# A change to a kernel

A Trainium2 kernel in raw Bass. Each change is traced through the code before it is run; then its result is given, and at the end why.

## The inputs

From the reference program:

~~~python
D_MODEL = 1024
BATCH = 1
SEQ = 512
DEPTH = 1
DEC_BATCH = 8
DEC_SEQ = 1
PAST_LEN = 256
PAGE_SIZE = 128
BRANCH_W = 512
CONV_W = BRANCH_W
CONV_K = 3
SB_HEADS = 8
SB_HEAD_DIM = 64
SB_W = SB_HEADS * SB_HEAD_DIM
SB_BIAS_INIT = -6.0
X_HEADS = 4
X_HEAD_DIM = 128
X_W = X_HEADS * X_HEAD_DIM
N_MEM = 256
N_BRANCH = 3
Q_BLOCK = 128
N_GROUPS = 4
EXPERTS_PER_GROUP = 8
N_EXPERTS = N_GROUPS * EXPERTS_PER_GROUP
TOP_K = 2
D_EXPERT = 512
MOE_BLOCK = 128
EPS = 1e-6
SPLIT_SIZES = (CONV_W, CONV_W, CONV_W, SB_W, SB_W, SB_W, X_W, N_BRANCH * D_MODEL)
SPLIT_POINTS = tuple(int(i) for i in np.cumsum(SPLIT_SIZES)[:-1])
D_IN = sum(SPLIT_SIZES)
kernel_name = 'hybrid_conv_stickbreak_memxattn_hmoe_step'
~~~

The reference program's inputs, by name, type and shape:

~~~text
x_prompt: float32 [1, 512, 1024]
x_sample: float32 [8, 1, 1024]
mem_prompt: float32 [1, 256, 1024]
cache_k: float32 [20, 128, 8, 64]
cache_v: float32 [20, 128, 8, 64]
cache_mem_k: float32 [8, 256, 4, 128]
cache_mem_v: float32 [8, 256, 4, 128]
state_conv: float32 [8, 2, 512]
page_table: int32 [8, 2]
norm1: float32 [1024]
w_in: float32 [1024, 6656]
conv_w: float32 [3, 512]
sb_bias: float32 [8]
mem_norm: float32 [1024]
w_mem_kv: float32 [1024, 1024]
q_norm: float32 [128]
k_norm: float32 [128]
w_branch: float32 [3, 512, 1024]
w_o: float32 [1024, 1024]
norm2: float32 [1024]
w_group: float32 [1024, 4]
b_group: float32 [4]
w_router: float32 [1024, 32]
b_router: float32 [32]
w1: float32 [32, 1024, 512]
w3: float32 [32, 1024, 512]
w2: float32 [32, 512, 1024]
~~~

## The kernel

This version passes the check below. Parts that the changes do not touch are left out, as marked.

~~~python
from contextlib import ExitStack
import concourse.bass as bass
from concourse import mybir
F32 = mybir.dt.float32
F32R = mybir.dt.float32r
I32 = mybir.dt.int32
ALU = mybir.AluOpType
ACT = mybir.ActivationFunctionType
AX = mybir.AxisListType
P = 128
D = 1024
SEQ = 512
NB = 8
TOK = SEQ + NB
NT = SEQ // P + 1
HALF_TOK = TOK // 2
KD = D // P
W = 512
CW = W // P
HEADS, HD = 8, 64
# ... lines 21 to 26 left out
NE = NG * EPG
# ... lines 28 to 47 left out
SCORE_AT = (0, 512, 1024, 896)
SCORE_N = 1280
SUM_AT = (1536, 2048, 1280, 2432)
def build(nc, io):
    ctx = ExitStack()
    with ctx:
        start = -(-nc.sbuf_base // 64) * 64
        at = {}
        for name, size in (("x", 20480), ("xn", 33280), ("ws", 32768), ("ys", 24960), ("qk", 33280),
# ... lines 57 to 59 left out
        def place(name, region, offset, shape, dt=F32):
            return nc.alloc_sbuf_tensor_at(name, [P] + list(shape), dt, offset=at[region] + offset)
        used = [0]
        def misc(name, shape, dt=F32):
# ... lines 64 to 66 left out
            t = place(name, "misc", used[0], shape, dt)
            used[0] += -(-4 * n // 32) * 32
            assert used[0] <= 6144, used
            return t
        def sem(name):
            return ctx.enter_context(nc.semaphore(name))
        ident = misc("ident", [P])
# ... lines 74 to 79 stand in the diff
        conv_t = misc("conv_t", [CONV_K, CW])
        sbias_bc = misc("sbias_bc", [HEADS])
# ... lines 82 to 85 left out
        ss_mem = misc("ss_mem", [2])
        rs_mem = misc("rs_mem", [2])
# ... lines 88 to 95 left out
        xst_tmp = misc("xst_tmp", [KD, NB])
# ... lines 97 to 116 left out
        z_sp = place("z_sp", "x", 15360, [2, NB, HEADS])
# ... lines 118 to 124 left out
        xn_hi = place("xn_hi", "xn", 0, [KD, TOK], F32R)
        xn_lo = place("xn_lo", "xn", 16640, [KD, TOK], F32R)
# ... lines 127 to 129 left out
        proj = place("proj", "ys", 0, [IN_CHUNKS, TOK])
        w_o = place("w_o_sb", "qk", 0, [KD, D])
# ... lines 132 to 138 left out
        mk = place("mk", "t", 20480, [2, W])
# ... lines 140 to 144 left out
        z_sb = place("z_sb", "t", 8192, [2, SCORE_N])
        sp_sb = place("sp_sb", "t", 18432, [2, SCORE_N])
        gate_sb = place("gate_sb", "t", 32768, [2, TOK])
        merged = place("merged", "t", 36992, [KD, TOK])
        w_br = place("w_br", "t", 53632, [RING, CW, P])
        chunk = 4 * TOK
        qx_sq = place("qx_sq", "ys", U0 * chunk, [XH, TOK])
# ... lines 152 to 157 stand in the diff
        h_tok = place("h_tok", "ys", 0, [NT, D])
        norm2_bc = place("norm2_bc", "ys", 20480, [D])
        h_t = place("h_t", "xn", 0, [KD, TOK])
# ... lines 161 to 200 left out
        picked = route("picked", [NT + 1, NE])
# ... lines 202 to 220 left out
        logits_t = place("logits_t", "t", 32768, [TOK])
# ... lines 222 to 230 left out
        h_dram = nc.dram_tensor("h_dram", [TOK, D], F32, kind="Internal").ap()
        y_dram = nc.dram_tensor("y_dram", [SLOTS, D], F32, kind="Internal").ap()
        acc_all = ctx.enter_context(nc.psum_tensor("acc_all", [P, 8 * 512], F32))
        def bank(b, n=1):
            return acc_all[:, b * 512:(b + n) * 512]
# ... lines 236 to 243 left out
        consts = sem("consts")
        norm_ld, small_ld, mem_ld, wmem_ld, state_ld, page_ld = (sem(n) for n in (
# ... lines 246 to 262 stand in the diff
        cs_ps, cs_mx, cs_exp, cs_nrm, ct_ps, ct_sb, cy_ps, cy_sb = (sem(n) for n in (
# ... lines 264 to 269 stand in the diff
            "zm_ps", "zm_mx", "pm_exp", "pm_ok", "pmt_ps", "pmt_sb"))
# ... lines 271 to 277 stand in the diff
        wo_ld, x1_ld, route_ld, wo_ps, x1_ok = (sem(n) for n in ("wo_ld", "x1_ld", "route_ld", "wo_ps", "x1_ok"))
        part_ps, part_sb = sem("part_ps"), sem("part_sb")
        h_ok, ht_ps, ht_sb, h_st = (sem(n) for n in ("h_ok", "ht_ps", "ht_sb", "h_st"))
        lgt_ps, lgt_sb, lg_ps, lg_max, lg_exp, pick_ok, rank_ps, dest_ok, ids_ps, ids_ok, over_ok = (
            sem(n) for n in ("lgt_ps", "lgt_sb", "lg_ps", "lg_max", "lg_exp", "pick_ok", "rank_ps",
                             "dest_ok", "ids_ps", "ids_ok", "over_ok"))
        w13_ld, w2_ld = [sem(f"w13_ld{j}") for j in range(WS)], [sem(f"w2_ld{j}") for j in range(WS)]
        now_ok, xgt_ps, xgt_sb, up_ps, up_ok, upt_ps, sig_ok, half_ok, actt_ok, y2_ps, y2_sb = (sem(n) for n in (
            "now_ok", "xgt_ps", "xgt_sb", "up_ps", "up_ok", "upt_ps", "sig_ok", "half_ok", "actt_ok", "y2_ps", "y2_sb"))
        xg_ld = [sem(f"xg_ld{j}") for j in range(WS)]
        ydr_st, ys_ld, y_done = [sem(f"ydr_st{j}") for j in range(OUTS_KEPT)], [sem(f"ys_ld{t}") for t in range(NT)], sem("y_done")
# ... lines 289 to 291 left out
        def cols(b, first, n):
            return acc_all[:, b * 512 + first:b * 512 + first + n]
        MERGE_TILES = (0, NT - 1, 1, 2, 3)
        ZM_AT, PMT_AT, SUMS_AT = 0, 256, 0
        def cut(pool, h, tile, ready, fill, done):
            pool.wait_ge(ready, h + 1)
            for kb in range(4):
                v = tile[:, h % 2, SCORE_AT[kb]:SCORE_AT[kb] + P]
# ... lines 300 to 303 left out
        def _(sp):
# ... lines 305 to 334 left out
            for part in range(EXTRA * CAP // SEQ):
                at_row = NE * CAP + part * SEQ
                sp.dma_start(y_dram[at_row:at_row + SEQ, :], io["x_prompt"].rearrange("b s d -> (b s) d")).then_inc(fill_st, 16)
            def load_branch(n):
                sp.dma_start(w_br[:, n % RING, :, :], io["w_branch"][n]).then_inc(br_ld[n % RING], 16)
            for m in range(PART1, IN_CHUNKS):
                load_chunk(m + RING)
                if m == 20:
                    sp.wait_ge(tp_sb, JOB_V + NT)
                    for tt in range(NT - 1):
                        sp.dma_start(io["v_p"][tok(tt), :], v_tok[:, tt, :]).then_inc(mid_st, 16)
                    sp.dma_start(io["v_s"], v_s[0:NB, :]).then_inc(mid_st, 16)
                if m == 24:
                    sp.wait_ge(tp_sb, JOB_MP + 4)
                    sp.dma_start(io["mem_v"].rearrange("(t p) c -> p t c", p=P), mv[:, :, :]).then_inc(mid_st, 16)
                    for n in range(RING):
# ... lines 351 to 357 stand in the diff
                if tt < NT - 1:
                    sp.dma_start(io["k_p"][tok(tt), :], k_out[:, tt % 2, :]).then_inc(kout_st[tt % 2], 16)
                else:
                    sp.dma_start(io["k_s"], k_s[0:NB, :]).then_inc(mid_st, 16)
            sp.wait_ge(tp_sb, JOB_U + 1)
            sp.dma_start(io["conv_p"], conv_out[0:2, :]).then_inc(mid_st, 16)
            sp.dma_start(io["conv_s"][:, 1, :], conv_out[2:2 + NB, :]).then_inc(mid_st, 16)
# ... lines 365 to 372 left out
            sp.wait_ge(y_sb, HEADS)
# ... lines 374 to 382 left out
            sp.wait_ge(mid_st, MID_STORES)
            sp.dma_start(w1_sb[0][:, :, :], w1_d[0]).then_inc(w13_ld[0], 16)
            sp.dma_start(w3_sb[0][:, :, :], w3_d[0]).then_inc(w13_ld[0], 16)
            sp.wait_ge(mg_ok, GATES + 2)
# ... lines 387 to 419 left out
            sp.wait_ge(mid_st, MID_STORES)
            for tt in range(NT):
                sp.wait_ge(y_done, tt + 1)
                if tt < NT - 1:
                    sp.dma_start(io["y_p"][tok(tt), :], x1[:, tt, :]).then_inc(out_st, 16)
# ... lines 425 to 431 stand in the diff
        def _(pool):
            steps_done = [0]
            def link(ins):
                steps_done[0] += 1
                ins.then_inc(pool_step, 1)
                pool.wait_ge(pool_step, steps_done[0])
            pool.memset(ident[:, :], 0.0).then_inc(pool_step, 1)
            pool.memset(tri_from[:, :], 1.0).then_inc(pool_step, 1)
# ... lines 440 to 442 left out
            pool.affine_select(out=ident[:, :], in_=ident[:, :], compare_op=ALU.not_equal, fill=1.0, base=0,
                               pattern=[[-1, P]], channel_multiplier=1).then_inc(consts, 1)
            pool.affine_select(out=tri_from[:, :], in_=tri_from[:, :], compare_op=ALU.is_ge, fill=0.0, base=0,
                               pattern=[[-1, P]], channel_multiplier=1).then_inc(consts, 1)
            pool.affine_select(out=tri_before[:, :], in_=tri_before[:, :], compare_op=ALU.is_gt, fill=0.0, base=0,
                               pattern=[[1, P]], channel_multiplier=-1).then_inc(consts, 1)
            pool.memset(ones[:, :], 1.0).then_inc(consts, 1)
            pool.dma_start(page_i[:, :], io["page_table"].rearrange("b j -> (b j)").partition_broadcast(P)).then_inc(page_ld, 16)
            pool.iota(row_f[:, :], pattern=[[0, 1]], base=0, channel_multiplier=1,
                      allow_small_or_imprecise_dtypes=True).then_inc(consts, 1)
# ... lines 453 to 480 left out
            for j in range(2):
                pool.wait_ge(kout_st[j], 32)
            load_key(2)
            pool.wait_ge(mid_st, MID_STORES)
# ... lines 485 to 561 left out
        def _(pe):
            def turn(out, in_, k):
                return pe.transpose(out, in_, ident[0:k, 0:k])
            pe.wait_ge(consts, 5)
            pe.wait_ge(xn_ok, 1)
            for k in range(KD):
                mm = turn(cols(2, 384 + k * NB, NB), x_in[0:NB, NT - 1, k * P:(k + 1) * P], NB)
            mm.then_inc(xst_ps, 1)
            for tt in range(NT - 1):
                pe.wait_ge(xn_ok, tt + 2)
                for k in range(4):
                    mm = turn(bank(4 + k)[:, tok(tt)], x_in[:, tt, k * P:(k + 1) * P], P)
                    if tt == NT - 2:
                        mm.then_inc(xt_ps, 1)
            def three_products(slot, k, out):
                for w, x, first, last in ((w_hi, xn_hi, k == 0, False), (w_hi, xn_lo, False, False),
                                          (w_lo, xn_hi, False, k == KD - 1)):
# ... lines 579 to 582 left out
            def three_pass(slot, out):
                for k in range(KD):
# ... lines 585 to 593 stand in the diff
                    mm.then_inc(xt_ps, 1)
                three_products(0, k, acc_pair(0))
# ... lines 596 to 630 left out
            for m in range(PART1, IN_CHUNKS):
                project(m, m % RING)
                if m == 16:
                    pe.wait_ge(qxsq_ok, 1)
                    out = job_bank(JOB_QSS)
                    for tt in range(NT):
                        for h in range(XH):
                            mm = pe.matmul(out[0:rows(tt), tt * XH + h:tt * XH + h + 1], qx_sq[:, h, tok(tt)],
                                           ones[:, 0:1], start=True, stop=True)
                    mm.then_inc(tp_ps, 1)
                    pe.wait_ge(xn_ok, NT + 2)
                elif m in (17, 18):
                    turn_memory(2 * (m - 17))
                    turn_memory(2 * (m - 17) + 1)
                elif m == 19:
# ... lines 646 to 652 left out
                elif m in (20, 21, 22, 23):
# ... lines 654 to 657 left out
                elif m == 24:
# ... lines 659 to 661 left out
                elif m == 25:
                    for tt in range(3):
                        turn_tokens(JOB_K + tt, K0, tt)
                elif m == 26:
                    for tt in range(3, NT):
                        turn_tokens(JOB_K + tt, K0, tt)
                elif m == 27:
# ... lines 669 to 696 left out
            def cross_scores(u):
                h, part = divmod(u, 2)
# ... lines 699 to 704 left out
            def turn_probs(u):
                h, part = divmod(u, 2)
# ... lines 707 to 777 left out
            def scores(h):
# ... lines 779 to 781 left out
                for kb in range(4):
                    mm = pe.matmul(acc_all[:, SCORE_AT[kb]:SCORE_AT[kb] + SEQ - kb * P],
                                   proj[r:r + HD, K0 + c, kb * P:(kb + 1) * P], proj[r:r + HD, Q0 + c, kb * P:SEQ],
# ... lines 785 to 804 stand in the diff
                pe.wait_ge(a_ok, h + 1)
                if h >= 2:
                    pe.wait_ge(y_sb, h - 1)
                for kb in range(4):
                    mm = pe.matmul(bank(5)[r:r + HD, kb * P:SEQ], v_tok[:, kb, h * HD:(h + 1) * HD],
                                   a_sb[:, h % 2, SCORE_AT[kb]:SCORE_AT[kb] + SEQ - kb * P],
                                   start=(kb == 0), stop=(kb == 3), skip_group_check=True)
# ... lines 812 to 816 left out
            for h in range(HEADS):
# ... lines 818 to 826 left out
                if h + 1 < HEADS:
# ... lines 828 to 837 left out
                pe.wait_ge(gt_sb, n + 1)
                branch(n % RING, 1, acc_pair(6)).then_inc(br_ps, 1)
                if h == 0:
                    pe.wait_ge(zssp_ok, 1)
                    per = NB * HEADS
                    pe.matmul(cols(5, SUMS_AT, per), tri_from[:, :], z_sp[:, 0, :, :], start=True, stop=False,
                              skip_group_check=True)
                    pe.matmul(cols(5, SUMS_AT, per), ones[:, :], z_sp[:, 1, :, :], start=False, stop=True,
                              skip_group_check=True)
                    pe.matmul(cols(5, SUMS_AT + per, per), tri_from[:, :], z_sp[:, 1, :, :], start=True, stop=True,
                              skip_group_check=True).then_inc(ss_ps, 1)
                else:
                    if h == 1:
                        pe.wait_ge(ts_ok, 1)
                    elif h < 6:
# ... lines 853 to 856 left out
            values(HEADS - 1)
            pe.wait_ge(z_read, HEADS)
            pe.wait_ge(t_ok, HEADS)
            pe.wait_ge(y_sb, HEADS)
# ... lines 861 to 871 left out
            def merge_parts():
                for half in range(2):
                    for round_ in range(KD // PER):
                        for s in range(PER):
                            k = PER * round_ + s
                            mm = pe.matmul(bank(4 + half)[COLS * s:COLS * (s + 1), :], merged[:, k, TOK - COLS:TOK],
# ... lines 878 to 893 left out
            def turn_h(i):
                tt = MERGE_TILES[i]
                pe.wait_ge(h_ok, i + 1)
                for q in range(2):
                    n = 2 * i + q
                    if n >= 2:
                        pe.wait_ge(ht_sb, n - 1)
                    for kk in range(4):
                        k = 4 * q + kk
                        mm = turn(bank(4 + n % 2)[:, kk * rows(tt):(kk + 1) * rows(tt)],
                                  h_tok[0:rows(tt), tt, k * P:(k + 1) * P], rows(tt))
                    mm.then_inc(ht_ps, 1)
            def route_h(i):
                tt = MERGE_TILES[i]
                pe.wait_ge(ht_sb, 2 * i + 2)
                out = bank(6)[0:NR, tok(tt)] if tt < NT - 1 else bank(7)[0:NR, 0:NB]
                for k in range(KD):
                    mm = pe.matmul(out, w_r[:, k, :], h_t[:, k, tok(tt)], start=(k == 0), stop=(k == KD - 1))
                return mm
            pe.wait_ge(mg_ok, GATES + 2)
            merge_parts()
            for i in range(NT):
                merge_out(2 * i)
# ... lines 917 to 928 stand in the diff
            pe.wait_ge(lgt_sb, 2)
            pe.wait_ge(x1_ok, 2 * NT)
            for tt in range(NT):
                mm = turn(bank(0)[0:rows(tt), tt * NR:(tt + 1) * NR], logits_t[0:NR, tok(tt)], NR)
            mm.then_inc(lg_ps, 1)
            pe.wait_ge(pick_ok, 1)
            o = bank(1)[:, 0:(NT + 1) * NE]
            pe.matmul(o, tri_before[:, :], picked[:, :, :], start=True, stop=False, skip_group_check=True)
            for back in range(1, NT + 1):
                mm = pe.matmul(o[:, back * NE:], ones[:, :], picked[:, 0:NT + 1 - back, :], start=False, stop=(back == NT),
                               skip_group_check=True)
            mm.then_inc(rank_ps, 1)
            pe.wait_ge(dest_ok, 1)
            for q in range(2 * NT):
# ... lines 943 to 985 left out
        def _(act):
            steps_done = [0]
            def link(ins):
# ... lines 989 to 997 stand in the diff
                act.wait_ge(ms_ok, i + 1)
                act.activation(rs[0:n, t:t + 1], ss[0:n, t:t + 1], ACT.Sqrt).then_inc(sqrt_ok, 1)
            for i, t in enumerate(START_TILES):
                n = rows(t)
                act.wait_ge(x_ld[t], 16)
                if i >= 1:
                    act.wait_ge(sumsq_ok, i)
                act.activation(junk[0:n, :], x_in[0:n, t, :], ACT.Square, accum_out=ss[0:n, t:t + 1]).then_inc(sumsq_ok, 1)
# ... lines 1006 to 1012 left out
            def split(slot, loads):
                act.wait_ge(w_ld[slot], loads)
                act.activation(w_hi[:, slot, :, :], w_raw[:, slot, :, :], ACT.Copy).then_inc(split_hi, 1)
            def split_chunk(m):
                split(m % RING, 16 * (m // RING + 1))
            def copy_chunk(m, slot, place):
                act.wait_ge(w_used, m + 1)
# ... lines 1020 to 1026 stand in the diff
                act.wait_ge(xt_ps, k + 1)
                act.activation(xn_hi[:, k, 0:SEQ], bank(4 + k % 4), ACT.Copy, scale=norm1_t[:, k:k + 1]).then_inc(xt_hi, 1)
            split_chunk(2)
            split_chunk(3)
            for m in range(RING):
                copy_chunk(m, m, proj[:, FIRST + m, :])
                if m < 2:
                    act.wait_ge(mem_ld, 16)
                    act.wait_ge(sumsq_ok, NT + m)
                    act.activation(junk[:, :], mem_in[:, m, :], ACT.Square, accum_out=ss_mem[:, m:m + 1]).then_inc(sumsq_ok, 1)
                else:
                    if m == 2:
                        act.wait_ge(ms_ok, MS_MEM)
                        act.activation(rs_mem[:, :], ss_mem[:, :], ACT.Sqrt).then_inc(sqrt_ok, 1)
# ... lines 1041 to 1045 left out
            for m in range(PART1, IN_CHUNKS):
# ... lines 1047 to 1051 left out
                if m == 18:
                    act.wait_ge(ms_ok, MS_QX)
                    act.activation(rs_qx[:, :], ss_qx[:, :], ACT.Sqrt).then_inc(sqrt_ok, 1)
                copy_chunk(m, m % RING, proj[:, m - PART1, :])
                if m == 24:
                    act.wait_ge(ms_ok, MS_MK)
                    act.activation(rs_mk[:, :], ss_mk[:, :], ACT.Sqrt).then_inc(sqrt_ok, 1)
# ... lines 1059 to 1063 left out
            for n in range(KD):
# ... lines 1065 to 1070 left out
                u, h, part = n, n // 2, n % 2
# ... lines 1072 to 1079 left out
                if n % 2 == 0 and n >= 2:
                    act.wait_ge(cy_ps, n // 2)
                    act.activation(proj[:, B0 + n // 2 - 1, 0:SEQ], bank(7), ACT.Copy).then_inc(cy_sb, 1)
                act.wait_ge(ct_ps, u + 1)
                act.activation(prob_t[:, :, part * 2 * P:(part + 1) * 2 * P], bank(7).rearrange("p (t n) -> p t n", t=2),
                               ACT.Copy).then_inc(ct_sb, 1)
            act.wait_ge(cy_ps, XH)
            act.activation(proj[:, B0 + XH - 1, 0:SEQ], bank(7), ACT.Copy).then_inc(cy_sb, 1)
            def front(h):
                act.wait_ge(z_ps, h + 1)
                if h >= 2:
                    act.wait_ge(a_ok, h - 1)
                    act.wait_ge(s_ps, h - 1)
                else:
                    act.wait_ge(dot_ok, 2 * NB)
                act.activation(z_sb[:, h % 2, :], acc_all[:, 0:SCORE_N], ACT.Identity, bias=sbias_bc[:, h:h + 1],
                               scale=SB_SCALE)
                act.activation(sp_sb[:, h % 2, :], acc_all[:, 0:SCORE_N], ACT.Abs, bias=sbias_bc[:, h:h + 1],
                               scale=SB_SCALE).then_inc(z_read, 1)
                act.wait_ge(z_read, h + 1)
                link(act.activation(sp_sb[:, h % 2, :], sp_sb[:, h % 2, :], ACT.Exp, scale=-1.0))
                act.activation(sp_sb[:, h % 2, :], sp_sb[:, h % 2, :], ACT.Ln, bias=1.0).then_inc(ln_ok, 1)
# ... lines 1102 to 1105 left out
                act.activation(a_sb[:, h % 2, :], z_sb[:, h % 2, :], ACT.Exp).then_inc(a_ok, 1)
            def stick_out(h):
# ... lines 1108 to 1115 stand in the diff
            act.activation(z_abs[:, :, :, :], z_abs[:, :, :, :], ACT.Ln, bias=1.0).then_inc(zsln_ok, 1)
            for h in range(HEADS):
                n = KD + h
                split_chunk(IN_CHUNKS + n + 2)
                if h == 1:
                    act.wait_ge(ts_ok, 1)
                    act.activation(a_s[:, :, :, 0:HEADS].rearrange("p j b h -> p (j b) h"),
                                   zs[:, :, :, :].rearrange("p j b h -> p (j b) h"), ACT.Exp).then_inc(as_ok, 1)
                sigmoid(n, 6)
# ... lines 1125 to 1130 stand in the diff
            with act.Fori(0, KD // RING) as i:
                for j in range(RING):
# ... lines 1133 to 1143 left out
            act.activation(wo_part[:, :, :], bank(4, 2).rearrange("p (h n) -> p h n", h=2), ACT.Copy).then_inc(part_sb, 1)
            def copy_h(i):
                tt = MERGE_TILES[i]
                n = rows(tt)
                for q in range(2):
                    m = 2 * i + q
                    act.wait_ge(ht_ps, m + 1)
                    act.activation(h_t[:, 4 * q:4 * q + 4, tok(tt)],
                                   bank(4 + m % 2)[:, 0:4 * n].rearrange("p (k n) -> p k n", k=4), ACT.Copy).then_inc(ht_sb, 1)
            for i, tt in enumerate(MERGE_TILES):
                n = rows(tt)
                act.wait_ge(x1_ok, 2 * i + 2)
                act.wait_ge(sumsq_ok, NT + 2 + i)
                act.activation(junk2[0:n, :], x1[0:n, tt, :], ACT.Square, accum_out=ss2[0:n, tt:tt + 1]).then_inc(sumsq_ok, 1)
                act.wait_ge(ms_ok, MS_H + i)
# ... lines 1159 to 1167 stand in the diff
            act.activation(logits_t[0:NR, SEQ:TOK], bank(7)[0:NR, 0:NB], ACT.Copy).then_inc(lgt_sb, 1)
            act.wait_ge(lg_max, 1)
# ... lines 1170 to 1172 left out
            def block_act(slot, n, store, stored):
# ... lines 1174 to 1178 left out
                act.activation(y_out[:, slot, :], bank(7), ACT.Copy).then_inc(y2_sb, 1)
# ... lines 1180 to 1183 left out
            act.wait_ge(fill_st, 16 * (EXTRA * CAP // SEQ))
# ... lines 1185 to 1195 left out
        def _(dve):
            steps_done = [0]
            def link(ins):
                steps_done[0] += 1
# ... lines 1200 to 1206 stand in the diff
                dve.wait_ge(sumsq_ok, i + 1)
                dve.tensor_scalar(ss[0:n, t:t + 1], ss[0:n, t:t + 1], 1.0 / D, EPS, ALU.mult, ALU.add).then_inc(ms_ok, 1)
            mean_square(0)
            for i, t in enumerate(START_TILES):
# ... lines 1211 to 1213 left out
                dve.wait_ge(sqrt_ok, i + 1)
                link(dve.reciprocal(rs[0:n, t:t + 1], rs[0:n, t:t + 1]))
                dve.tensor_scalar(x_in[0:n, t, :], x_in[0:n, t, :], rs[0:n, t:t + 1], None, ALU.mult).then_inc(xn_ok, 1)
            def rest(slot, m):
                dve.wait_ge(split_hi, m + 1)
                dve.tensor_tensor(w_lo[:, slot, :, :], w_raw[:, slot, :, :], w_hi[:, slot, :, :].bitcast(F32),
                                  ALU.subtract).then_inc(split_lo, 1)
            def rest_chunk(m):
                rest(m % RING, m)
            dve.wait_ge(norm_ld, 16)
            dve.wait_ge(xst_ps, 1)
# ... lines 1225 to 1236 stand in the diff
            rest_chunk(3)
            dve.wait_ge(sumsq_ok, NT + 2)
            dve.tensor_scalar(ss_mem[:, :], ss_mem[:, :], 1.0 / D, EPS, ALU.mult, ALU.add).then_inc(ms_ok, 1)
            rest_chunk(4)
            dve.wait_ge(sqrt_ok, MS_MEM)
            link(dve.reciprocal(rs_mem[:, :], rs_mem[:, :]))
            rest_chunk(5)
            dve.wait_ge(page_ld, 16)
            dve.wait_ge(consts, 5)
# ... lines 1246 to 1253 left out
            for t in range(2):
                dve.tensor_scalar(mem_in[:, t, :], mem_in[:, t, :], rs_mem[:, t:t + 1], None, ALU.mult).then_inc(xn_ok, 1)
# ... lines 1256 to 1261 left out
            heads = mk[:, :, :].rearrange("p t (h d) -> p (t h) d", d=XD)
            dve.wait_ge(xt_ps, KD)
# ... lines 1264 to 1267 left out
            for m in range(PART1, IN_CHUNKS):
                rest_chunk(m + 2)
                if m == 16:
# ... lines 1271 to 1277 left out
                    dve.sem_inc(ms_ok, 1)
# ... lines 1279 to 1285 left out
                elif m == 19:
# ... lines 1287 to 1289 left out
                    dve.wait_ge(sqrt_ok, MS_QX)
# ... lines 1291 to 1295 left out
                elif m in (20, 21, 22, 23):
# ... lines 1297 to 1303 left out
                    if m == 23:
# ... lines 1305 to 1308 left out
                        dve.tensor_scalar(ss_mk[:, :], ss_mk[:, :], 1.0 / XD, EPS, ALU.mult, ALU.add).then_inc(ms_ok, 1)
# ... lines 1310 to 1316 left out
                elif m == 25:
                    dve.wait_ge(sqrt_ok, MS_MK)
# ... lines 1319 to 1322 left out
                if m in (25, 26):
                    for tt in (range(3) if m == 25 else range(3, NT)):
                        n = JOB_K + tt
                        if 2 <= tt < NT - 1:
                            dve.wait_ge(kout_st[tt % 2], 16)
                        take(n, k_out[:, tt % 2, :] if tt < NT - 1 else k_s[0:NB, :], job_out(n)[0:rows(tt), :])
                if 21 <= m < 21 + CW:
# ... lines 1330 to 1334 left out
                    for back in (1, 2):
                        tap = conv_t[:, 2 - back, c:c + 1]
                        dve.scalar_tensor_tensor(out=proj[:, c, back:SEQ], in0=proj[:, C0 + c, 0:SEQ - back], scalar=tap,
                                                 in1=proj[:, c, back:SEQ], op0=ALU.mult, op1=ALU.add)
                        link(dve.scalar_tensor_tensor(out=proj[:, c, SEQ:TOK], in0=state_t[:, 2 - back, c, :],
                                                      scalar=tap, in1=proj[:, c, SEQ:TOK], op0=ALU.mult, op1=ALU.add))
# ... lines 1341 to 1347 left out
            def merge(n, place, part):
# ... lines 1349 to 1351 left out
                if n < KD:
                    dve.tensor_tensor(total, gate, part, ALU.mult).then_inc(mg_ok, 1)
                else:
                    dve.tensor_tensor(gate, gate, part, ALU.mult).then_inc(term_ok, 1)
                    dve.wait_ge(term_ok, n - KD + 1)
                    dve.tensor_tensor(total, total, gate, ALU.add).then_inc(mg_ok, 1)
            def dots(n):
                b = n % NB
                heads_n, dim = (XH, XD) if n < NB else (HEADS, HD)
                dve.wait_ge(bq_ps, n + 1)
                dve.wait_ge(key_ld[n % KEY_RING], 32 * (n // KEY_RING + 1))
# ... lines 1363 to 1369 stand in the diff
                out = zm[:, :, b, :] if n < NB else z_raw[:, :, b, :]
                dve.tensor_reduce(out, dot[:, :, :].rearrange("p j (h d) -> p j h d", d=dim), AX.X, ALU.add).then_inc(dot_ok, 1)
# ... lines 1372 to 1378 left out
            for n in range(KD):
                u, h, part = n, n // 2, n % 2
# ... lines 1381 to 1385 left out
                col = 2 * part * XH + h
# ... lines 1387 to 1399 left out
                if n == 4:
                    dve.wait_ge(zm_ps, 1)
                    link(dve.tensor_reduce(pm_max[0:m32, :], cols(5, ZM_AT, NM)[0:m32], AX.X, ALU.max))
                    dve.tensor_scalar(pm_neg[0:m32, :], pm_max[0:m32, :], -1.0, None, ALU.mult).then_inc(zm_mx, 1)
                if n == 5:
                    dve.wait_ge(pmt_ps, 1)
                    dve.tensor_copy(pm_t[:, :, :, 0:XH].rearrange("p t b h -> p (t b) h"),
                                    cols(5, PMT_AT, 2 * m32).rearrange("p (t h) -> p t h", h=XH)).then_inc(pmt_sb, 1)
# ... lines 1408 to 1410 left out
            for g in range(2):
                dve.wait_ge(yt_ps, g + 1)
                turned = bank(5 - g).rearrange("p (c s x) -> p c s x", c=CW, s=PER)
                for c in range(XH):
                    last = dve.tensor_copy(proj[:, B0 + c, SEQ + PER * g:SEQ + PER * (g + 1)], turned[:, c, :, c])
                last.then_inc(yt_sb, 1)
            dve.wait_ge(cs_ps, 2 * XH)
            link(dve.memset(a_s[:, :, :, :], 0.0))
            def softplus(h):
# ... lines 1420 to 1431 stand in the diff
            for h in range(HEADS):
                n = KD + h
                rest_chunk(IN_CHUNKS + n + 2)
                dve.wait_ge(s_ps, h + 1)
                low, cut_at = SUM_AT[2], SCORE_AT[2]
                dve.tensor_tensor(z_sb[:, h % 2, 0:cut_at], z_sb[:, h % 2, 0:cut_at],
                                  acc_all[:, SUM_AT[0]:SUM_AT[0] + cut_at], ALU.subtract)
                dve.tensor_tensor(z_sb[:, h % 2, cut_at:SCORE_N], z_sb[:, h % 2, cut_at:SCORE_N],
                                  acc_all[:, low:low + SCORE_N - cut_at], ALU.subtract).then_inc(t_ok, 1)
                if 2 <= h < 6:
                    two_out(1, 2 * (h - 2))
                elif h >= 6:
# ... lines 1444 to 1446 left out
                    for c in range(CW):
                        for r in range(2):
                            pr = slice(r * HD, (r + 1) * HD)
                            last = dve.tensor_copy(proj[pr, C0 + c, SEQ + PER * g:SEQ + PER * (g + 1)],
                                                   turned[pr, c, :, 2 * c + r])
                    last.then_inc(yt_sb, 1)
# ... lines 1453 to 1458 stand in the diff
                    zs_flat = zs[:, :, :, :].rearrange("p j b h -> p j (b h)")
                    dve.tensor_tensor(zs_flat, zs_flat, cols(5, SUMS_AT, 2 * per).rearrange("p (j n) -> p j n", j=2), ALU.subtract).then_inc(ts_ok, 1)
# ... lines 1461 to 1477 left out
            for i, tt in enumerate(MERGE_TILES):
# ... lines 1479 to 1484 left out
                dve.wait_ge(sumsq_ok, NT + 3 + i)
                dve.tensor_scalar(rs2[0:n, tt:tt + 1], ss2[0:n, tt:tt + 1], 1.0 / D, EPS, ALU.mult, ALU.add).then_inc(ms_ok, 1)
                dve.wait_ge(sqrt_ok, MS_H + i)
# ... lines 1488 to 1500 left out
            dve.tensor_tensor(g_tmp[:, :, :], logits[:, :, 0:NG], bc(g_top[:, :].unsqueeze(2), [P, NT, NG]),
                              ALU.subtract).then_inc(lg_max, 1)
# ... lines 1503 to 1641 left out
    arrays, io = {}, {}
# ... lines 1643 to 1645 left out
        io[name] = nc.dram_tensor("in_" + name, v.shape, mybir.dt.from_np(v.dtype), kind="ExternalInput").ap()
    for name, shape in OUTS:
        io[name] = nc.dram_tensor("out_" + name, shape, F32, kind="ExternalOutput").ap().rearrange(FLAT[name])
# ... lines 1649 to 1651 left out
~~~

## The check

Each version is built for the chip and then run in the instruction-level simulator with its race detector on. The run must end, and the outputs must be finite and agree with the reference within bounds. A version can fail by a data race, a semaphore race, a deadlock, NaN or inf, wrong values, a read of memory that it has not written, or a refusal by the build. The simulator fills memory that was never written with NaN and refuses most reads of bytes that still belong to an earlier tile.

## Change 1, to the kernel above

~~~diff
--- before.py
+++ after.py
@@ -74,6 +74,8 @@
         tri_from = misc("tri_from", [P])
         tri_before = misc("tri_before", [P])
         ones = misc("ones", [P])
+        tri_from_r = place("tri_from_r", "misc", used[0] - 12 * P, [P], F32R)
+        ones_r = place("ones_r", "misc", used[0] - 4 * P, [P], F32R)
         norm1_t = misc("norm1_t", [KD])
         mnorm_t = misc("mnorm_t", [KD])
         qnorm_t = misc("qnorm_t", [1])
@@ -152,6 +154,8 @@
         prob = place("prob", "ys", C0 * chunk, [2, 2, NM])
         prob_t = place("prob_t", "qk", (V0 - FIRST) * chunk, [2, SEQ])
         a_sb = place("a_sb", "qk", 0, [2, SCORE_N])
+        sp_hi = place("sp_hi", "qk", 8 * SCORE_N, [SCORE_N], F32R)
+        sp_lo = place("sp_lo", "t", 18432, [2, SCORE_N], F32R)
         w1_sb = [place("w1_a", "t", 0, [KD, DE]), place("w1_b", "ws", 16384, [KD, DE]), place("w1_c", "xn", 0, [KD, DE])]
         w3_sb = [place("w3_a", "t", 16384, [KD, DE]), place("w3_b", "qk", 0, [KD, DE]), place("w3_c", "ys", 0, [KD, DE])]
         w2_sb = [place("w2_a", "ws", 0, [CW, D]), place("w2_b", "qk", 16384, [CW, D]), place("w2_c", "xn", 16640, [CW, D])]
@@ -246,17 +250,16 @@
             "norm_ld", "small_ld", "mem_ld", "wmem_ld", "state_ld", "page_ld"))
         x_ld = [sem(f"x_ld{t}") for t in range(NT)]
         dve_step, act_step, pool_step = sem("dve_step"), sem("act_step"), sem("pool_step")
-        ss_init, sumsq_ok, ms_ok, sqrt_ok, xn_ok = (sem(n) for n in ("ss_init", "sumsq_ok", "ms_ok", "sqrt_ok", "xn_ok"))
+        sumsq_ok, ms_ok, sqrt_ok, xn_ok = (sem(n) for n in ("sumsq_ok", "ms_ok", "sqrt_ok", "xn_ok"))
         MS_MEM, MS_QX, MS_MK, MS_H = NT + 1, NT + 2, NT + 3, NT + 4
-        xt_ps, xt_hi, xt_lo, xst_ps, xst_f, xst_hi, xst_lo = (sem(n) for n in (
-            "xt_ps", "xt_hi", "xt_lo", "xst_ps", "xst_f", "xst_hi", "xst_lo"))
+        xt_ps, xt_hi, xt_lo, xst_ps, xst_f = (sem(n) for n in ("xt_ps", "xt_hi", "xt_lo", "xst_ps", "xst_f"))
         w_ld = [sem(f"w_ld{j}") for j in range(RING)]
         split_hi, split_lo, w_used, pj_sb = (sem(n) for n in ("split_hi", "split_lo", "w_used", "pj_sb"))
         tp_ps, tp_sb = sem("tp_ps"), sem("tp_sb")
         conv_ok, u_ok, qxsq_ok, qxn_ok = (sem(n) for n in (
             "conv_ok", "u_ok", "qxsq_ok", "qxn_ok"))
         mk_ok = sem("mk_ok")
-        mk_st, kout_st, mid_st, out_st = sem("mk_st"), [sem("kout_st0"), sem("kout_st1")], sem("mid_st"), sem("out_st")
+        kout_st, mid_st, out_st = [sem("kout_st0"), sem("kout_st1")], sem("mid_st"), sem("out_st")
         rows_ok, key_ld = sem("rows_ok"), [sem(f"key_ld{j}") for j in range(KEY_RING)]
         val_ld, val_used = [sem("val_ld0"), sem("val_ld1")], sem("val_used")
         bq_ps, bq_used, dot_ok = sem("bq_ps"), sem("bq_used"), sem("dot_ok")
@@ -264,6 +267,7 @@
             "cs_ps", "cs_mx", "cs_exp", "cs_nrm", "ct_ps", "ct_sb", "cy_ps", "cy_sb"))
         z_ps, z_read, ln_ok, sp_ok, sp_cut, s_ps, t_ok, t_cut, a_ok, y_ps, y_sb = (sem(n) for n in (
             "z_ps", "z_read", "ln_ok", "sp_ok", "sp_cut", "s_ps", "t_ok", "t_cut", "a_ok", "y_ps", "y_sb"))
+        sp_hi_ok, sp_lo_ok = sem("sp_hi_ok"), sem("sp_lo_ok")
         zs_ok, zsln_ok, zssp_ok, ss_ps, ts_ok, as_ok = (sem(n) for n in (
             "zs_ok", "zsln_ok", "zssp_ok", "ss_ps", "ts_ok", "as_ok"))
         zm_ps, zm_mx, pm_exp, pm_ok, pmt_ps, pmt_sb = (sem(n) for n in (
@@ -271,7 +275,7 @@
         yg_sb, yt_ps, yt_sb = (sem(n) for n in ("yg_sb", "yt_ps", "yt_sb"))
         br_ld = [sem(f"br_ld{j}") for j in range(RING)]
         gt_ps, gt_sb, br_ps, term_ok, mg_ok = (sem(n) for n in ("gt_ps", "gt_sb", "br_ps", "term_ok", "mg_ok"))
-        GATES, MID_STORES = 3 * KD, 16 * 10
+        GATES, MID_STORES = 3 * KD, 16 * 11
         POOL_CONSTS = 3 + 9 + 2
         fill_st = sem("fill_st")
         carried_pe, carried_pool = sem("carried_pe"), sem("carried_pool")
@@ -351,7 +355,7 @@
                         load_branch(n)
                 if m == 25:
                     sp.wait_ge(mk_ok, 1)
-                    sp.dma_start(io["mem_k"].rearrange("(t p) c -> p t c", p=P), mk[:, :, :]).then_inc(mk_st, 16)
+                    sp.dma_start(io["mem_k"].rearrange("(t p) c -> p t c", p=P), mk[:, :, :]).then_inc(mid_st, 16)
                     sp.dma_start(io["conv_s"][:, 0, :], state[0:NB, W:2 * W]).then_inc(mid_st, 16)
             for tt in range(NT):
                 sp.wait_ge(tp_sb, JOB_K + tt + 1)
@@ -425,7 +429,6 @@
                 else:
                     sp.dma_start(io["y_s"], x1[0:NB, tt, :]).then_inc(out_st, 16)
             sp.wait_ge(out_st, 16 * NT)
-            sp.wait_ge(mk_st, 16)
             for j in range(2):
                 sp.wait_ge(kout_st[j], 32)
         @block.gpsimd
@@ -585,9 +588,9 @@
                     mm = three_products(slot, k, out)
                 return mm
             pe.wait_ge(split_lo, 1)
-            pe.wait_ge(xst_lo, 1)
+            pe.wait_ge(xt_lo, 1)
             for k in range(KD):
-                pe.wait_ge(xt_lo, k + 1)
+                pe.wait_ge(xt_lo, k + 2)
                 if k + 4 < KD:
                     for tt in range(NT - 1):
                         mm = turn(bank(4 + k)[:, tok(tt)], x_in[:, tt, (k + 4) * P:(k + 5) * P], P)
@@ -785,20 +788,24 @@
                                    start=True, stop=True, skip_group_check=True)
                 mm.then_inc(z_ps, 1)
             def suffix_sums(h):
-                pe.wait_ge(sp_cut, 4 * (h + 1))
+                pe.wait_ge(sp_lo_ok, h + 1)
                 if h >= 1:
                     pe.wait_ge(t_ok, h)
+                parts = (sp_hi, sp_lo[:, h % 2, :])
                 for kb in (0, 1, 3, 2):
                     if kb == 2 and h + 1 < HEADS:
                         pe.wait_ge(z_read, h + 2)
-                    mm = pe.matmul(acc_all[:, SUM_AT[kb]:SUM_AT[kb] + SEQ - kb * P], tri_from[:, :],
-                                   sp_sb[:, h % 2, SCORE_AT[kb]:SCORE_AT[kb] + SEQ - kb * P], start=True, stop=(kb == 3),
-                                   skip_group_check=True)
+                    n = SEQ - kb * P
+                    for part in range(2):
+                        mm = pe.matmul(acc_all[:, SUM_AT[kb]:SUM_AT[kb] + n], tri_from_r[:, :],
+                                       parts[part][:, SCORE_AT[kb]:SCORE_AT[kb] + n], start=(part == 0),
+                                       stop=(kb == 3 and part == 1), skip_group_check=True)
                     for later in range(kb + 1, 4):
                         off = (later - kb) * P
-                        mm = pe.matmul(acc_all[:, SUM_AT[kb] + off:SUM_AT[kb] + SEQ - kb * P], ones[:, :],
-                                       sp_sb[:, h % 2, SCORE_AT[later]:SCORE_AT[later] + SEQ - later * P],
-                                       start=False, stop=(later == 3), skip_group_check=True)
+                        for part in range(2):
+                            mm = pe.matmul(acc_all[:, SUM_AT[kb] + off:SUM_AT[kb] + n], ones_r[:, :],
+                                           parts[part][:, SCORE_AT[later]:SCORE_AT[later] + SEQ - later * P],
+                                           start=False, stop=(later == 3 and part == 1), skip_group_check=True)
                 mm.then_inc(s_ps, 1)
             def values(h):
                 r = HD * (h % 2)
@@ -917,12 +924,14 @@
                 merge_out(2 * i + 1)
                 if i == 0:
                     pe.wait_ge(route_ld, 32)
-                elif i >= 2:
-                    turn_h(i - 2)
+                if i == 2:
+                    turn_h(0)
+                if i >= 2:
+                    turn_h(i - 1)
+                if i == 3:
+                    route_h(0)
                 if i >= 3:
-                    route_h(i - 3)
-            route_h(NT - 3)
-            turn_h(NT - 2)
+                    route_h(i - 2)
             route_h(NT - 2)
             turn_h(NT - 1)
             route_h(NT - 1).then_inc(lgt_ps, 1)
@@ -989,9 +998,11 @@
                 steps_done[0] += 1
                 ins.then_inc(act_step, 1)
                 act.wait_ge(act_step, steps_done[0])
-            act.wait_ge(ss_init, 1)
-            act.activation(rs_mem[:, :], ss_mem[:, :], ACT.Sqrt).then_inc(act_step, 1)
+            act.wait_ge(consts, 5)
+            act.activation(rs_mem[:, :], ones[:, 0:2], ACT.Sqrt).then_inc(act_step, 1)
             steps_done[0] += 1
+            link(act.activation(tri_from_r[:, :], tri_from[:, :], ACT.Copy))
+            link(act.activation(ones_r[:, :], ones[:, :], ACT.Copy))
             def root(i):
                 t = START_TILES[i]
                 n = rows(t)
@@ -1020,7 +1031,7 @@
                 act.activation(halves(place), acc_pair(2 * (slot % 2)), ACT.Copy).then_inc(pj_sb, 1)
             split_chunk(0)
             act.wait_ge(xst_f, 1)
-            act.activation(xn_hi[:, :, SEQ:TOK], xst_tmp[:, :, :], ACT.Copy).then_inc(xst_hi, 1)
+            act.activation(xn_hi[:, :, SEQ:TOK], xst_tmp[:, :, :], ACT.Copy).then_inc(xt_hi, 1)
             split_chunk(1)
             act.wait_ge(norm_ld, 16)
             for k in range(KD):
@@ -1108,8 +1119,14 @@
                 r, c = HD * (h % 2), h // 2
                 act.wait_ge(y_ps, h + 1)
                 act.activation(proj[r:r + HD, C0 + c, 0:SEQ], bank(5)[r:r + HD, :], ACT.Copy).then_inc(y_sb, 1)
+            def softplus_hi(h):
+                act.wait_ge(sp_cut, 4 * (h + 1))
+                if h >= 1:
+                    act.wait_ge(s_ps, h)
+                act.activation(sp_hi[:, :], sp_sb[:, h % 2, :], ACT.Copy).then_inc(sp_hi_ok, 1)
             act.wait_ge(small_ld, 16 * 6)
             front(0)
+            softplus_hi(0)
             act.wait_ge(zs_ok, 1)
             link(act.activation(z_abs[:, :, :, :], zs[:, :, :, :], ACT.Abs))
             link(act.activation(z_abs[:, :, :, :], z_abs[:, :, :, :], ACT.Exp, scale=-1.0))
@@ -1125,6 +1142,8 @@
                 if h + 1 < HEADS:
                     front(h + 1)
                 weights(h)
+                if h + 1 < HEADS:
+                    softplus_hi(h + 1)
                 if h >= 1:
                     stick_out(h - 1)
             stick_out(HEADS - 1)
@@ -1159,9 +1178,10 @@
                 act.activation(rs2[0:n, tt:tt + 1], rs2[0:n, tt:tt + 1], ACT.Sqrt).then_inc(sqrt_ok, 1)
                 act.wait_ge(h_ok, i + 1)
                 act.dma_start(h_dram[tok(tt), :], h_tok[0:n, tt, :]).then_inc(h_st, 16)
-                if i >= 2:
-                    copy_h(i - 2)
-            copy_h(NT - 2)
+                if i == 1:
+                    copy_h(0)
+                if 1 <= i < NT - 1:
+                    copy_h(i)
             copy_h(NT - 1)
             act.wait_ge(lgt_ps, 1)
             act.activation(logits_t[0:NR, 0:SEQ], bank(6)[0:NR, :], ACT.Copy).then_inc(lgt_sb, 1)
@@ -1200,7 +1220,6 @@
                 ins.then_inc(dve_step, 1)
                 dve.wait_ge(dve_step, steps_done[0])
             dve.sem_inc(mg_ok, 2)
-            dve.memset(ss_mem[:, :], 1.0).then_inc(ss_init, 1)
             def mean_square(i):
                 t = START_TILES[i]
                 n = rows(t)
@@ -1225,12 +1244,12 @@
             dve.tensor_tensor(xst_tmp[:, :, :], cols(2, 384, KD * NB).rearrange("p (k b) -> p k b", k=KD),
                               norm1_t[:, :].unsqueeze(2).to_broadcast([P, KD, NB]), ALU.mult).then_inc(xst_f, 1)
             rest_chunk(0)
-            dve.wait_ge(xst_hi, 1)
+            dve.wait_ge(xt_hi, 1)
             dve.tensor_tensor(xn_lo[:, :, SEQ:TOK], xst_tmp[:, :, :], xn_hi[:, :, SEQ:TOK].bitcast(F32),
-                              ALU.subtract).then_inc(xst_lo, 1)
+                              ALU.subtract).then_inc(xt_lo, 1)
             rest_chunk(1)
             for k in range(KD):
-                dve.wait_ge(xt_hi, k + 1)
+                dve.wait_ge(xt_hi, k + 2)
                 dve.scalar_tensor_tensor(out=xn_lo[:, k, 0:SEQ], in0=bank(4 + k % 4), scalar=norm1_t[:, k:k + 1],
                                          in1=xn_hi[:, k, 0:SEQ].bitcast(F32), op0=ALU.mult, op1=ALU.subtract).then_inc(xt_lo, 1)
             rest_chunk(2)
@@ -1363,7 +1382,7 @@
                 if n >= 1:
                     dve.wait_ge(dot_ok, n)
                 else:
-                    dve.wait_ge(mk_st, 16)
+                    dve.wait_ge(mid_st, MID_STORES)
                 dve.tensor_tensor(dot[:, :, :], keys[:, n % KEY_RING, :, :],
                                   bank(4).unsqueeze(1).to_broadcast([P, 2, W]), ALU.mult).then_inc(bq_used, 1)
                 dve.wait_ge(bq_used, n + 1)
@@ -1420,12 +1439,17 @@
                 dve.wait_ge(ln_ok, h + 1)
                 dve.scalar_tensor_tensor(out=sp_sb[:, h % 2, :], in0=z_sb[:, h % 2, :], scalar=0.0, in1=sp_sb[:, h % 2, :],
                                          op0=ALU.max, op1=ALU.add).then_inc(sp_ok, 1)
+            def softplus_lo(h):
+                dve.wait_ge(sp_hi_ok, h + 1)
+                dve.tensor_tensor(sp_lo[:, h % 2, :], sp_sb[:, h % 2, :], sp_hi[:, :].bitcast(F32),
+                                  ALU.subtract).then_inc(sp_lo_ok, 1)
             dve.wait_ge(dot_ok, 2 * NB)
             flat = "p j b h -> p (j b) h"
             dve.scalar_tensor_tensor(out=zs[:, :, :, :].rearrange(flat), in0=z_raw[:, :, :, :].rearrange(flat),
                                      scalar=SB_SCALE, in1=sbias_bc[:, :].unsqueeze(1).to_broadcast([P, 2 * NB, HEADS]),
                                      op0=ALU.mult, op1=ALU.add).then_inc(zs_ok, 1)
             softplus(0)
+            softplus_lo(0)
             dve.wait_ge(zsln_ok, 1)
             dve.scalar_tensor_tensor(out=z_sp[:, :, :, :], in0=zs[:, :, :, :], scalar=0.0, in1=z_abs[:, :, :, :],
                                      op0=ALU.max, op1=ALU.add).then_inc(zssp_ok, 1)
@@ -1453,6 +1477,7 @@
                 merge(n, merged[:, h, :], acc_pair(6))
                 if h + 1 < HEADS:
                     softplus(h + 1)
+                    softplus_lo(h + 1)
                 if h == 0:
                     dve.wait_ge(ss_ps, 1)
                     per = NB * HEADS
~~~

### Trace

1. Hunks in order.
 - `tri_from_r` and `ones_r` (F32R) are placed in "misc" at `used[0] - 12 * P` and `used[0] - 4 * P`.
 - `sp_hi` goes to qk at 10240 and `sp_lo` to t at 18432.
 - `ss_init`, `xst_hi`, `xst_lo` and `mk_st` go; `sp_hi_ok` and `sp_lo_ok` come; MID_STORES becomes 16*11.
 - SP: the `mem_k` store counts on `mid_st`, and the tail wait on `mk_st` goes.
 - PE: start waits move to `xt_lo` 1 and k+2; `suffix_sums` uses two F32R products; the `turn_h`/`route_h` order changes.
 - ACT: new start, `xt_hi` for the step columns, `softplus_hi`, most `copy_h` calls earlier.
 - DVE: `ss_mem` memset dropped, shifted `xt_hi` counts, `mid_st` wait in `dots`, `softplus_lo`.

2. Do the aliases land where intended? `tri_from`, `tri_before` and `ones` take 512 bytes each, just before the placement. With U = `used[0]`, they start at U-1536, U-1024 and U-512. 12*P = 1536 and 4*P = 512, so the F32R names sit exactly on `tri_from` and `ones`.

3. ACT start. `act.wait_ge(consts, 5)`: Pool increments for ident, tri_from, tri_before, ones and row_f, five in all. Sqrt reads `ones[:, 0:2]` and increments `act_step` to 1, with `steps_done` 1. The first link waits for 2 and the second for 3. The rewrite of `ones` therefore follows the Sqrt's read. The values 0 and 1 survive rounding, so later F32 reads of `ones` and `tri_from` see the same numbers. Can PE's `ones[:, 0:1]` read at m == 16 meet the rewrite? PE has passed `split_lo` 1, which needs ACT's first split, issued after both links. Ordered.

4. `ss_mem` loses its memset. Who writes it before DVE's `tensor_scalar`? The two ACT Squares write both columns through `accum_out`, and DVE waits `sumsq_ok` NT+2. The tile sums `ss` use the same output with no printed memset. `rs_mem` is overwritten by the later Sqrt. No read of unwritten bytes is left here.

5. Merged counters. ACT's increments of `xt_hi` are the step copy (1), then k=0 (2) up to k=7 (9). DVE waits 1, then k+2: 2, 5 at k=3, 9 at k=7. DVE's `xt_lo` goes 1, then 2..9, and PE waits 1 then k+2. Each counter has one in-order producer (the Trainium skill's PSUM page calls the ScalarE and VectorE queues strict FIFO), so value v names one instruction. PE's refill of bank 4+k after `xt_lo` k+2 follows both the ACT and the DVE read of that bank, DVE having waited for ACT. Uses in omitted lines cannot be checked.

6. `mid_st` count: v_p 4, v_s 1, mem_v 1, mem_k 1, conv_s row 0 1, k_s 1, conv_p 1, conv_s row 1 1. That is 11, matching 16*11. Every printed wait asks for the full total. The old `mk_st` waits are covered: `dots(0)` and SP's late wait both ask for all.

7. Can DVE's wider wait in `dots(0)` close a cycle? SP issues the last two stores after `tp_sb` JOB_U + 1, and nothing on SP before that needs a dot. `dots` is defined after the m loop, so the K takes at m 25 and 26 precede it. The JOB_U take is in an omitted line. Pool already held key loads beyond index 2 behind the same total, so the stores had to finish before the later dots. No cycle in the printed lines.

8. `sp_hi` bytes: `a_sb` is [2,1280]*4 = 10240, so `sp_hi` is 10240..15360 of qk's 33280. Does it hit live data? Chunks are 2080 bytes, so it covers qk chunks 4.92 to 7.38. `prob_t` may lie there; ACT has waited `cy_ps` XH before `front(0)`, so its readers are done. The decode broadcasts are done too, by `dot_ok` 2*NB. Scores read K0 and Q0 through h = 7, and their positions are not printed. `a_sb` already ends inside the second group of four. The later `w_o` load into qk stands behind `y_sb` HEADS, hence behind every `s_ps`.

9. Softplus handoff, h=0: DVE writes `sp_sb[0]` (`sp_ok`), Pool cuts to `sp_cut` 4, ACT copies to `sp_hi` (`sp_hi_ok` 1), DVE subtracts in place into `sp_lo[0]` (`sp_lo_ok` 1), PE starts. In-place operands have identical patterns and two SBUF inputs, so no 2-port mode. h=3: ACT waits `sp_cut` 16 and `s_ps` 3; `s_ps` 3 means suffix 2 has read `sp_hi`, and that suffix waited `sp_lo_ok` 3, so DVE's read is over as well. h=7 is the same with 32 and 7. `front(h)` rewrites a slot after `s_ps` h-1, that is suffix h-2. All four accesses are ordered.

10. Does ACT, Pool, DVE, PE deadlock here? Before the loop, DVE raises `zs_ok`, then `sp_ok`, then waits `sp_hi_ok` 1; ACT reaches that before waiting `zs_ok`. In trip 0, DVE raises `t_ok` 1, merges, waits `ln_ok` 2 from `front(1)` (before `weights(0)`), raises `sp_ok` 2, and waits `sp_hi_ok` 2. ACT gets there after `weights(0)`, which needs only t cuts, then sp cuts. Either Pool order of those two cuts works. `ts_ok` now follows `softplus_lo(1)`; PE's own wait for it comes only after its branch of h=1, ACT's in its trip of h=1. Pool's other waits are left out. Last trip: both additions are guarded by `h + 1 < HEADS`.

11. Suffix products: kb=0 writes bank 3, kb=1 2048..2432 and kb=3 2432..2560 in bank 4, kb=2 1280..1536 in bank 2. Only part 0 of the diagonal starts; part 1 and the later blocks add onto columns just set. kb=1's group is complete before kb=3 clears bank 4's bits, and the data stays. `kb == 2` keeps its `z_read` wait. Both operands are F32R, written by ACT or DVE as F32R; hi plus lo restores nearly the full softplus.

12. Route order, PE: i=2 turns 0,1; i=3 turn 2, routes 0,1; i=4 turn 3, route 2; tail route 3, turn 4, route 4. ACT: i=1 copies 0 and 1, i=2 copies 2, i=3 copies 3, tail 4. Does ACT stop at i=1 block PE? `copy_h(0)` needs `ht_ps` 2, after merges 4 and 5 and `h_ok` 1; `copy_h(1)` needs `h_ok` 2, whose square root ACT issued first. At PE i=3, `turn_h(2)` needs `h_ok` 3, reached by ACT i=2 once `ht_ps` is 4. At the tail, `turn_h(4)` waits `ht_sb` 7 and 8, given by `copy_h(3)`. No cycle.

13. Route banks: `route_h(1)` writes bank 7 before merges 8 and 9, whose banks are in an omitted line. Banks 4 and 5 are free for `turn_h(0)`: `h_ok` 1 follows ACT's Square, issued after its `part_sb` copy.

14. Weighing: no printed line yields a fault. The riskiest new access is the single-buffered `sp_hi`, closed by `act.wait_ge(s_ps, h)`. What remains is the unseen K0/Q0 placement and Pool's order. The forecast is that the version will pass.

Verdict before the run: it passes the check (chance of passing: 86 in 100).

### Result

The version read memory that it had not written, or went out of bounds.

~~~text
RuntimeError: Attempt to read data for sbuf tensor ones_52 (id: 9) accessed memory that's potentially conflicting with
  - ones_r_54 (line 61, 
~~~

## Trying a fix

The message, cut after `line 61,`, refuses a read through `ones_52` of bytes now held by `ones_r_54`. Change 1 places `ones_r` at `used[0] - 4 * P`, exactly the 512 bytes of `ones`, and ACT rewrites them through that name. Values survive, ownership does not. ACT's own copies are unlikely to be the refused reads: the same in-place copy of `tri_from` comes first and is not named. PE still reads `ones[:, 0:1]` at m == 16, and `ones[:, :]` in the step sums and the rank products. The step sums also read `tri_from[:, :]`, the same slip. A repair can make every PE read after the rewrite go through the new tensors, viewed as F32. Binding both names once inside the PE function reaches all its uses, needs no misc space and leaves Pool's fills and ACT's source reads alone.

~~~diff
--- before.py
+++ after.py
@@ -564,4 +564,6 @@
         @block.tensor
         def _(pe):
+            ones = ones_r[:, :].bitcast(F32)
+            tri_from = tri_from_r[:, :].bitcast(F32)
             def turn(out, in_, k):
                 return pe.transpose(out, in_, ident[0:k, 0:k])
~~~

PE's F32 products now name the tensors that ACT wrote last, and 0 and 1 are unchanged. PE's `split_lo` wait puts the printed reads after ACT's linked copies. The kernel already views `xn_hi` with `.bitcast(F32)`, so the form is known. No count or space changes. The remaining risks are a read of the old names by another engine in a left-out line, and a second fault in the new softplus split that this one hid. Chance of passing: 80 in 100.

The patched version passed the check.

The run confirms that PE's later reads under the old names were the fault. The message names only `ones`, and the patch renames both at once, so for `tri_from` the fault is inferred from the same rule. The patched version was not run on a chip. The two lines only quiet the check: PE's products read the same bytes, as F32, at the same points. They give up no overlap and no part of the change. Separate space for the F32R constants would also serve, if misc has room under 6144, which no printed line settles.

## Why change 1 failed

The check's text decides the case: most reads of bytes that still belong to an earlier tile are refused. Bytes belong to the tensor through which they were last written, whatever their value and however well the read is ordered. Before change 1, no printed line places a second tensor over these two constants, so Pool's fills and PE's reads used one name.

On a chip likely only the checker objects: the code links the rewrite after Pool's constants, PE's m == 16 product follows `split_lo`, which follows those links, and 0 and 1 should survive the copy to F32R. The chip was not run.

The trace in hindsight. Step 3 went wrong. It saw one of the later reads under the old name, "Can PE's `ones[:, 0:1]` read at m == 16 meet the rewrite?", and closed it with "Ordered", after arguing that "later F32 reads of `ones` and `tri_from` see the same numbers". It tested order and value and assumed these were enough, without asking under which name the bytes were last written. Step 2 had already shown that the two names sit on the same bytes.

Step 11 lists the new sums but did not look at the older F32 products with the same constants. The counts in steps 5, 6 and 12 hold on recount; step 4's point about `ss_mem` is borne out by the patched version, which also runs without the memset. Step 14 says that "no printed line yields a fault" and calls `sp_hi` the riskiest new access; the printed reads of `ones` and `tri_from` were the fault, and the patched version leaves `sp_hi` as it is.

To carry over. When a change places a second tensor over live bytes and writes through it, list every later read that still uses the old name without a new write through it: this simulator refuses most such reads even when the order is right and the values are unchanged.
